# A change to a kernel

A Trainium2 kernel in raw Bass. Each change is traced through the code before it is run; then its result is given, and at the end why.

## The inputs

From the reference program:

~~~python
D_MODEL = 1024
BATCH = 1
SEQ = 512
DEPTH = 2
N_MIXERS = 2
N_MLA_LAYERS = (DEPTH + 1) // 2
N_DIL_LAYERS = DEPTH // 2
MLA_HEADS = 16
MLA_NOPE = 64
MLA_ROPE = 32
MLA_QK = MLA_NOPE + MLA_ROPE
MLA_V = 64
Q_LORA = 3 * D_MODEL // 8
KV_LORA = D_MODEL // 4
MLA_IN = Q_LORA + KV_LORA + MLA_ROPE
ROPE_THETA = 10000.0
Q_BLOCK = 128
DIL_GROUPS = ((128, 1), (512, 4), (2048, 16))
N_DIL_GROUPS = len(DIL_GROUPS)
DIL_HEADS = 16
DIL_HEAD_DIM = 64
DIL_IN = N_DIL_GROUPS * 3 * DIL_HEADS * DIL_HEAD_DIM
N_BUCKETS = 32
MAX_DISTANCE = 1024
D_FF = 4 * D_MODEL
N_MOD = 6
EPS = 1e-6
N_EVEN = (DEPTH + 1) // 2
N_ODD = DEPTH // 2
D_MIX = D_MODEL
A_DK = 128
A_DV = 128
A_WIDTH = D_MIX // 2
A_HEADS = A_WIDTH // A_DK
A_IN = 5 * A_WIDTH
HGRN_CHUNK = 32
B_DH = 64
B_WIDTH = D_MIX - A_WIDTH
B_HEADS = B_WIDTH // B_DH
DECAY_LORA = 64
AAA_LORA = 64
GATE_LORA = 128
B_SPLIT = (B_WIDTH, B_WIDTH, B_WIDTH, DECAY_LORA, DECAY_LORA, AAA_LORA, AAA_LORA, GATE_LORA)
B_IN = sum(B_SPLIT)
def setup_inputs(seed=0):
    out = dict(first_inputs(seed))
    for name, value in second_inputs(seed + 1).items():
        if name != "x":
            out[name + "_2"] = value
    return out
def setup_inputs(seed=0):
    import zlib
    import numpy as np
    out = dict(_drawn_inputs(seed))
    spreads = {}
    factors = {'norm_mix': 5.898,
     'mla_g_qa': 8.0,
     'mla_g_kva': 4.549,
     'mla_g_q': 8.0,
     'mla_g_k': 8.0,
     'dil_g_q': 8.0,
     'dil_g_k': 8.0,
     'final_g_2': 3.057}
    for name, (base, spread) in spreads.items():
        noise = np.random.default_rng([zlib.crc32(name.encode()), seed]).standard_normal(out[name].shape)
        drawn = base * np.exp(spread * noise) if base else spread * noise
        out[name] = jnp.asarray(drawn.astype(out[name].dtype))
    for name, factor in factors.items():
        out[name] = (out[name] * factor).astype(out[name].dtype)
    return out
~~~

## The kernel

This version passes the check below. Parts that the changes do not touch are left out, as marked.

~~~python
import math
from contextlib import ExitStack
from dataclasses import dataclass
import numpy as np
import concourse.bass as bass
from concourse import mybir
from concourse.alu_op_type import AluOpType as ALU
F32 = mybir.dt.float32
F32R = mybir.dt.float32r
I32 = mybir.dt.int32
ACT = mybir.ActivationFunctionType
AX = mybir.AxisListType
# ... lines 13 to 21 left out
HEADS = 16
# ... lines 23 to 98 left out
    def at(self, name, n):
        return n + self.base[name]
# ... lines 101 to 112 left out
class Kernel:
    def __init__(self, nc, ctx, ins, consts, out):
        self.nc, self.ctx, self.ins, self.consts, self.out = nc, ctx, ins, consts, out
        self.sg = Signals(nc, ctx)
# ... lines 117 to 155 left out
        at = self.pcol[name] + i
        return self.cols[:, at:at + n]
    def start(self):
        nc, sg, ins = self.nc, self.sg, self.ins
# ... lines 160 to 178 left out
        loads, at = [], 0
# ... lines 180 to 196 left out
        PAIRS = 8
# ... lines 198 to 200 left out
        before = lambda x: sum(chunks(g) for g, _ in tiles[:x])
# ... lines 202 to 208 left out
        with nc.Block() as block:
# ... lines 210 to 328 left out
            def _(pe):
# ... lines 330 to 370 left out
                pe.sem_inc(sg["unit_done"], 2)
                pe.sem_inc(sg["w_split"], 2)
                pe.sem_inc(sg["out_free"], KT)
        loads_in = [16 * EARLY // 2] * 2
        sg.passed(ada_used=EARLY, ada_in0=loads_in[0], ada_in1=loads_in[1], ada_sum=1, ada_acc=1)
        sg.over(rows_clear=1, x_in=16, const_in=16 * (len(RESIDENT) - len(first)), rows_in=16 * n_loads, cols_ready=6, sig_c=2,
                rows_T=6, x_T=KT, xT_ready=KT, pos_all=16, small_in=16, table_clear=1, table_in=16 * 20, ident_in=32,
                points=len(tiles), padded=1,
                bias_full=before(len(tiles)), bias_copied=before(len(tiles)), bias_stored0=16 * len(tiles) // 2,
                bias_stored1=16 * len(tiles) // 2)
# ... lines 381 to 386 left out
    def load_unit(self, sp, n, s, parts):
        sg = self.sg
        sp.wait_ge(sg["w_split"], sg.at("w_split", n + 1))
        for dst, src in parts:
            sp.dma_start(dst, src).then_inc(sg[f"w_in{s}"], 16)
    def stream_loads(self, sp, W, turns, halves=False):
# ... lines 393 to 405 left out
    def round_unit(self, eng, copy, n, in_slot, s, parts=1):
        sg = self.sg
        eng.wait_ge(sg[f"w_in{s}"], sg.at(f"w_in{s}", in_slot * (16 * parts)))
        eng.wait_ge(sg["unit_done"], sg.at("unit_done", n + 1))
# ... lines 410 to 417 left out
    def rest_unit(self, pool, n, s):
        sg = self.sg
        pool.wait_ge(sg["w_hi"], sg.at("w_hi", n + 1))
        self.nc.gpsimd.tensor_tensor(self.w_lo[:, s, :], self.w_raw[:, s, :], self.w_hi[:, s, :].bitcast(F32),
                                     ALU.subtract).then_inc(sg["w_split"], 1)
# ... lines 423 to 436 left out
    def unit_by_pass(self, pe, u, out, freed):
        sg = self.sg
# ... lines 439 to 448 left out
        last.then_inc(sg["unit_done"], 1)
# ... lines 450 to 460 left out
    def stream_products(self, pe, turns, normed=False):
        sg = self.sg
        def body(i, z):
            for u in range(UNITS):
                pe.wait_ge(sg["w_split"], sg.at("w_split", i * UNITS + (u + 1 + 2)))
                if normed and u < 2:
                    self.unit_by_pass(pe, u, lambda b: self.ps[:, z * TURN + b, :], lambda b: i * TURN + b + 1)
                    continue
                if normed:
                    pe.wait_ge(sg["h_split"], sg.at("h_split", 2 * u + 2))
                for b in range(TURN):
                    if u == 0:
                        pe.wait_ge(sg["out_free"], sg.at("out_free", i * TURN + b + 1))
                    for k in range(2):
                        last = self.three_passes(self.ps[:, z * TURN + b, :], u % 2, k * TURN * P + b * P, b, 2 * u + k,
                                                 u == 0 and k == 0, u == UNITS - 1 and k == 1)
                    if b == TURN - 1:
                        last.then_inc(sg["unit_done"], 1)
                    elif u == UNITS - 1:
                        last.then_inc(sg["out_full"], 1)
        self.by_turn(pe, turns, body)
    def stream_done(self, turns, parts=1, normed=False):
        n = UNITS * turns
        self.sg.passed(unit_done=n, w_in0=8 * n * parts, w_in1=8 * n * parts, w_hi=n, w_split=n,
                       out_full=(TURN - 1) * turns, out_free=TURN * turns)
        if normed:
            self.sg.passed(h_split=KT)
    def out_ready(self, eng, i, b):
        if b < TURN - 1:
            eng.wait_ge(self.sg["out_full"], self.sg.at("out_full", i * (TURN - 1) + b + 1))
        else:
            eng.wait_ge(self.sg["unit_done"], self.sg.at("unit_done", i * UNITS + UNITS + 2))
    def evacuate(self, eng, turns, op):
        def body(i, z):
            for b in range(TURN):
                self.out_ready(eng, i, b)
                op(i * TURN + b, self.ps[:, z * TURN + b, :]).then_inc(self.sg["out_free"], 1)
        self.by_turn(eng, turns, body)
    ADA_AT = 16 * 1024
    ADA_COLS = 6 * D
    def ada_acc(self, layer):
        return self.ring[:, 0:self.ADA_COLS] if layer == 0 else self.work(self.ADA_AT, (self.ADA_COLS,))
    def ada_slot(self, layer, s, n):
        home = self.h_free if layer == 0 else self.yT
        return home[:].rearrange("p k s -> p (k s)")[:, s * 2048:s * 2048 + n]
    def ada_source(self, layer, k, lo, n):
        if layer < 2:
            return self.ins["ada_w"][layer, bass.ts(k, P), lo:lo + n]
        return self.ins["ada_w_2"][layer - 2, lo // (3 * D), bass.ts(k, P), lo % (3 * D):lo % (3 * D) + n]
    def ada_sums(self, pe, bank, first=0, end=48, layer=0, signal=True):
        acc = self.ada_acc(layer)
        for m in range(first, end):
            last = self.nc.tensor.matmul(self.ps[:, bank, m:m + 1], acc[:, m * P:(m + 1) * P], self.c["ones"][:, 0:1],
                                         start=True, stop=True)
        if signal:
            last.then_inc(self.sg["ada_sum"], 1)
    def ada_bias(self, layer, bank, first=0, end=48):
        bias = self.col("ada_b", layer * 48, 48) if layer < 2 else self.col("ada_b_2", (layer - 2) * 48, 48)
        return self.nc.vector.tensor_tensor(self.mod[:, layer, first:end], self.ps[:, bank, first:end], bias[:, first:end], ALU.add)
    ADA_UNITS = [(k, 2048 * g) for g in range(3) for k in range(KT)]
    def ada_unit_load(self, sp, layer, n):
        k, lo = self.ADA_UNITS[n]
        if n >= 2:
            sp.wait_ge(self.sg["ada_used"], self.sg.at("ada_used", n - 1))
        for part in range(2 if layer >= 2 and lo < 3 * D < lo + 2048 else 1):
            if layer >= 2 and lo < 3 * D < lo + 2048:
                at, m = (lo, 3 * D - lo) if part == 0 else (3 * D, lo + 2048 - 3 * D)
            else:
                at, m = lo, 2048
            sp.dma_start(self.ada_slot(layer, n % 2, 2048)[:, at - lo:at - lo + m], self.ada_source(layer, k, at, m))\
                .then_inc(self.sg[f"ada_in{n % 2}"], 16)
    def ada_unit_add(self, v, layer, n):
        acc, b = self.ada_acc(layer), 0 if layer < 2 else 1
        k, lo = self.ADA_UNITS[n]
        loads = sum(16 * (2 if layer >= 2 and l < 3 * D < l + 2048 else 1) for _, l in self.ADA_UNITS[n % 2:n + 1:2])
        v.wait_ge(self.sg[f"ada_in{n % 2}"], self.sg.at(f"ada_in{n % 2}", loads))
        src, dst = self.ada_slot(layer, n % 2, 2048), acc[:, lo:lo + 2048]
        if k == 0:
            last = self.nc.vector.tensor_scalar(dst, src, self.cond[:, b, k:k + 1], None, ALU.mult)
        else:
            last = self.nc.vector.scalar_tensor_tensor(dst, src, self.cond[:, b, k:k + 1], dst, ALU.mult, ALU.add)
        last.then_inc(self.sg["ada_used"], 1)
        v.wait_ge(self.sg["ada_used"], self.sg.at("ada_used", n + 1))
    def ada_units_done(self, layer):
        loads = [sum(16 * (2 if layer >= 2 and l < 3 * D < l + 2048 else 1) for _, l in self.ADA_UNITS[s::2]) for s in range(2)]
# ... lines 546 to 552 stand in the diff
        dst = self.yT if split or layer is None else self.hT
        if layer is None:
            dst = self.hT
        gain = g if layer is None else self.gain
# ... lines 557 to 567 stand in the diff
            act.drain()
            nc.scalar.activation(self.rs[:], self.rs[:], ACT.Exp, scale=-0.5).then_inc(sg["rstd"], 1)
            if layer is not None:
                for k in range(KT):
# ... lines 572 to 579 stand in the diff
                pe.wait_ge(sg["squares"], sg.at("squares", k + 1))
                q = slice(32 * (k % 4), 32 * (k % 4) + 32)
                return nc.tensor.matmul(self.ps[q, bank, :], self.c["ones"][:, 0:32], self.yT[:, k, :],
                                        start=k < 4, stop=k >= 4)
            for k in range(4):
                part(k)
            if ada is not None:
                pe.wait_ge(sg["out_free"], sg.at("out_free", KT + 3))
                pe.wait_ge(sg["ada_acc"], sg.at("ada_acc", 1))
                self.ada_sums(pe, ada_bank, 0, 6, ada, False)
            for k in range(4, KT):
                last = part(k)
            last.then_inc(sg["parts"], 1)
            if ada is not None:
                self.ada_sums(pe, ada_bank, 6, 10, ada, False)
            pe.wait_ge(sg["parts_in"], sg.at("parts_in", 1))
            nc.tensor.matmul(self.ps[:, (bank + 1) % KT, :], self.c["ones"][:], self.yT[:, 0, :],
                             start=True, stop=True).then_inc(sg["sums"], 1)
            if ada is not None:
                self.ada_sums(pe, ada_bank, 10, 16, ada)
                if ada_end > 16:
                    pe.wait_ge(sg["out_free"], sg.at("out_free", 2 * KT))
                    self.ada_sums(pe, (bank + KT - 2) % KT, 16, ada_end, ada)
        @block.vector
        def _(v):
            v.wait_ge(sg["parts"], sg.at("parts", 1))
            nc.vector.tensor_copy(self.yT[:, 0, :], self.ps[:, bank, :]).then_inc(sg["parts_in"], 1)
            if ada is not None:
                v.wait_ge(sg["ada_sum"], sg.at("ada_sum", 1))
                self.ada_bias(ada, ada_bank, 0, 16)
                v.drain()
            if layer is not None:
                nc.vector.scalar_tensor_tensor(self.gain[:], self.mod[:, layer, 24 * sub + 8:24 * sub + 16],
                                               1.0, g, ALU.add, ALU.mult)
            v.wait_ge(sg["rstd"], sg.at("rstd", 1))
            v.drain()
            def rest(k):
                v.wait_ge(sg["shifted"], sg.at("shifted", k + 1))
                nc.vector.scalar_tensor_tensor(self.h_lo[:, k, :], dst[:, k, :], shift(k),
                                               self.h_hi[:, k, :].bitcast(F32), ALU.add, ALU.subtract)\
                    .then_inc(sg["h_split"], 1)
            for k in range(KT):
                nc.vector.scalar_tensor_tensor(dst[:, k, :], self.xT[:, k, :], gain[:, k:k + 1], self.rs[:],
                                               ALU.mult, ALU.mult).then_inc(sg["normed"], 1)
                if split and k >= 1:
                    rest(k - 1)
            if split:
                rest(KT - 1)
            if ada is not None and ada_end == 48:
                v.wait_ge(sg["ada_sum"], sg.at("ada_sum", 2))
                self.ada_bias(ada, (bank + KT - 2) % KT, 16, 48)
        sg.passed(squares=KT, parts=1, parts_in=1, sums=1, rstd=1, normed=KT, shifted=0 if layer is None else KT, out_free=KT)
        if ada is not None:
            sg.passed(ada_sum=2 if ada_end == 48 else 1, ada_acc=1)
    def first_row(self, act, r, units, parts, row):
        sg = self.sg
        act.wait_ge(sg[f"w_in{r}"], sg.at(f"w_in{r}", 16 * parts * (units // 2) + 16))
        act.wait_ge(sg["unit_done"], sg.at("unit_done", units + r + 1))
        self.act_copy(self.w_hi[:, r, :], self.w_raw[:, r, :]).then_inc(sg["w_hi"], 1)
        act.wait_ge(sg["made"], sg.at("made", r + 1))
        self.act_copy(self.h_hi[:, r, :], row).then_inc(sg["h_hi"], 1)
    def first_rest(self, v, r, row):
        sg = self.sg
        v.wait_ge(sg["h_hi"], sg.at("h_hi", r + 1))
        self.nc.vector.tensor_tensor(self.h_lo[:, r, :], row, self.h_hi[:, r, :].bitcast(F32), ALU.subtract)\
            .then_inc(sg["h_lo"], 1)
    def project_back(self, block, W, rhs, n_in, layer, sub, first_bank=0, made=None, ada=None, tail=None, act_rows=0, dve_rows=0):
        nc, sg = self.nc, self.sg
        src = W.rearrange("(k p) c -> k p c", p=P)
        per = n_in if n_in == KT else 2
        turns = n_in // per
        bank = lambda m: (m + first_bank) % KT
        def loop(eng, body, ends=False):
            if turns == 1:
                for j in range(per):
                    body(j, j == 0, j == per - 1, j, j // 2 + 1)
                return
            first = 1 if ends else 0
            if ends:
                for j in range(per):
# ... lines 660 to 667 left out
        def _(sp):
            if ada is None:
# ... lines 670 to 678 left out
        def _(act):
            def body(n, first, last, j, c):
                if isinstance(n, int) and n < act_rows:
                    return
                if tail is not None:
                    tail[0](act, n)
                self.round_unit(act, self.act_copy, n, c, j % 2)
                if made is not None and made(n, j) is not None:
# ... lines 687 to 693 left out
        def _(pe):
            def body(n, first, last, j, c):
                pe.wait_ge(sg["w_split"], sg.at("w_split", n + 1 + 2))
                pe.wait_ge(sg["h_lo"], sg.at("h_lo", n + 1))
                for m in range(KT):
# ... lines 699 to 701 left out
                    if m == KT - 1:
                        end.then_inc(sg["unit_done"], 1)
# ... lines 704 to 707 left out
        def _(v):
            def body(n, j):
                if tail is not None:
# ... lines 711 to 715 left out
            if ada is None:
# ... lines 717 to 727 left out
            for m in range(KT):
                if m < KT - 1:
                    v.wait_ge(sg["out_full"], sg.at("out_full", m + 1))
                else:
                    v.wait_ge(sg["unit_done"], sg.at("unit_done", n_in + 2))
# ... lines 733 to 735 left out
        sg.passed(unit_done=n_in, w_in0=8 * n_in, w_in1=8 * n_in, w_hi=n_in, w_split=n_in, out_full=KT - 1,
                  h_hi=n_in, h_lo=n_in)
        if ada is not None:
            self.ada_units_done(ada.layer)
    def mlp(self, block, layer, ada):
        nc, sg = self.nc, self.sg
# ... lines 742 to 793 left out
        sg.passed(made=tiles)
    def finish(self, block, src):
        nc, sg = self.nc, self.sg
# ... lines 797 to 828 left out
        nc, sg, ins = self.nc, self.sg, self.ins
# ... lines 830 to 978 left out
        sg.passed(squares_a=KT // 2, squares_v=KT // 2, sums=1, rstd=1, normed=KT, shifted=KT)
        sg.over(lat_full=6, lat_sq=5, lat_sums=2, rope_in=1, krot=1, lat_rstd=2, lat_in=5, v_full=8, v_out=8, mla_w_in=16 * KT,
                mla_w_v=32, mla_g=32, pos_in=16, angles=1)
# ... lines 982 to 1172 left out
        sg.passed(q_squared=HEADS, k_squared=HEADS, qk_sums=HEADS, qk_rstd=HEADS, qk_ready=HEADS, o_full=HEADS,
                  scores=HEADS * TT, probs=HEADS * TT, probs_T=HEADS * TT, probsT_in=HEADS * TT)
        self.turn_tokens(Otok, self.hT, lambda f: self.hT[:, f, :], lambda f, ps: ps, ada=(0, 16, 48))
        sg.over(late_in0=16 * HEADS // 2, late_in1=16 * HEADS // 2, late_used=HEADS, late_clear=1)
    def turn_tokens(self, tok, dst, out_view, in_view, ada=None):
        nc, sg = self.nc, self.sg
        with nc.Block() as block:
            @block.tensor
            def _(pe):
# ... lines 1182 to 1188 left out
                if ada is not None:
                    self.ada_sums(pe, 2, ada[1], ada[2], ada[0])
            @block.vector
            def _(v):
# ... lines 1193 to 1195 left out
                if ada is not None:
                    v.wait_ge(sg["ada_sum"], sg.at("ada_sum", 1))
                    self.ada_bias(ada[0], 2, ada[1], ada[2])
        sg.passed(turn_full=KT, turn_out=KT)
        if ada is not None:
# ... lines 1201 to 1207 left out
    def dilated(self):
        nc, sg, ins = self.nc, self.sg, self.ins
# ... lines 1210 to 1232 left out
        quarter = lambda w, n: w[:, n % 4 // 2, n % 2 * SEQ:(n % 2 + 1) * SEQ]
        PAIRS, SLOTS = HEADS // 2, 4
# ... lines 1235 to 1262 left out
        with nc.Block() as block:
            @block.sync
            def _(sp):
                def load(n):
                    kind, g, j, x = units[n]
                    raw = quarter(self.w_raw, n)
                    if n >= SLOTS:
                        sp.wait_ge(sg["w_split"], sg.at("w_split", n - SLOTS + 1 + 2))
# ... lines 1271 to 1312 left out
                for p in range(24):
# ... lines 1314 to 1329 left out
                    if p == 21:
                        sp.wait_ge(sg["w_split"], sg.at("w_split", len(units) + 2))
# ... lines 1332 to 1335 left out
                        sp.wait_ge(sg["unit_done"], sg.at("unit_done", len(units) + 2))
# ... lines 1337 to 1340 left out
            def _(pool):
# ... lines 1342 to 1363 left out
                def rest(n):
                    pool.wait_ge(sg["w_hi"], sg.at("w_hi", n + 1))
                    nc.gpsimd.tensor_tensor(quarter(self.w_lo, n), quarter(self.w_raw, n), quarter(self.w_hi, n).bitcast(F32),
                                            ALU.subtract).then_inc(sg["w_split"], 1)
# ... lines 1368 to 1384 left out
                for n in range(2):
                    pool.wait_ge(sg["w_hi"], sg.at("w_hi", len(units) + n + 1))
                    nc.gpsimd.tensor_tensor(self.w_lo[:, n, :], self.w_raw[:, n, :], self.w_hi[:, n, :].bitcast(F32),
                                            ALU.subtract).then_inc(sg["w_split"], 1)
            @block.tensor
            def _(pe):
                ident, blk = self.c["ident"][:], self.c["blk64"][:]
                at = [0]
                def begin(*unit):
                    n = at[0]
                    assert units[n] == unit, (n, units[n], unit)
                    pe.wait_ge(sg["w_split"], sg.at("w_split", n + 1 + 2))
                    at[0] += 1
                    return n
                def project(kind, p, x):
# ... lines 1400 to 1406 left out
                    for y in range(4):
# ... lines 1408 to 1410 left out
                        w_hi, w_lo = (quarter(w, n)[:, y * P:(y + 1) * P] for w in (self.w_hi, self.w_lo))
# ... lines 1412 to 1414 left out
                    last.then_inc(sg["unit_done"], 1)
                def values(some):
                    for _, g, m, _ in some:
# ... lines 1418 to 1421 left out
                        w_hi, w_lo = quarter(self.w_hi, n), quarter(self.w_lo, n)
# ... lines 1423 to 1428 left out
                        last.then_inc(sg["unit_done"], 1)
# ... lines 1430 to 1525 left out
            def _(act):
                at = [0]
                def round_to(end):
                    for n in range(at[0], min(end, len(units))):
                        slot = f"w_in{n % 4}"
                        act.wait_ge(sg[slot], sg.at(slot, 16 * (n // 4 + 1)))
                        if n >= SLOTS:
                            act.wait_ge(sg["unit_done"], sg.at("unit_done", n - SLOTS + 1 + 2))
                        nc.scalar.activation(quarter(self.w_hi, n), quarter(self.w_raw, n), ACT.Copy).then_inc(sg["w_hi"], 1)
                    at[0] = max(at[0], end)
                def rows_hi(g, ks):
                    r = DIL[g][1]
                    if g > 0:
                        act.wait_ge(sg["unit_done"], sg.at("unit_done", place[("q", g - 1, 7, 1)] + 3))
# ... lines 1540 to 1592 left out
                for p in range(24):
# ... lines 1594 to 1626 left out
                    if p == 22:
                        act.wait_ge(sg["unit_done"], sg.at("unit_done", len(units) + 2))
# ... lines 1629 to 1635 left out
            def _(v):
# ... lines 1637 to 1645 left out
                def raw(kind, p):
                    if p >= 24:
                        return
                    v.wait_ge(sg["unit_done"], sg.at("unit_done", place[(kind,) + divmod(p, 8) + (1,)] + 3))
# ... lines 1650 to 1680 left out
                def value_rows(g, n):
                    v.wait_ge(sg["unit_done"], sg.at("unit_done", filled(g, n) + 3))
# ... lines 1683 to 1779 left out
        sg.passed(unit_done=n, w_in0=16 * len(units[0::4]), w_in1=16 * len(units[1::4]), w_hi=n, w_split=n,
                  h_split=24, h_hi=24)
        sg.over(raw_q=24, raw_k=24, sq_q=24, sq_k=24, ss_q=24, ss_k=24, root_q=24, root_k=24, ready_q=24, ready_k=24,
                scores=32, added=64, maxed=64, probs=64, probs_T=64, probsT_in=64, pv=32, v_out=12, v_ready=6, o_out=24,
                o_stored=256, stats_T=3, stats_out=3, dil_g=192, bias_masked=48, bias_clear=2, lead=5, lead_e=2,
                w_in2=16 * len(units[2::4]), w_in3=16 * len(units[3::4]),
                **{f"bias_in{b}": bias_needed(31 if b >= 2 else 30, 0) for b in range(4)})
# ... lines 1787 to 1792 left out
    def dil_out(self, block, weight, layer):
        nc, sg = self.nc, self.sg
# ... lines 1795 to 1812 left out
        def _(act):
            def unit(n):
                self.round_unit(act, self.act_copy, n, n // 2 + 1, n % 2)
            for x in (fade, E[0:HEADS, 2, :]):
                act.wait_ge(sg["lse_c"], sg.at("lse_c", 1 if x is fade else 2))
# ... lines 1818 to 1822 left out
            for f in range(KT):
                act.wait_ge(sg["made"], sg.at("made", f + 1))
                self.act_copy(self.h_hi[:, f, :], self.hT[:, f, :]).then_inc(sg["h_hi"], 1)
                if f % 2 == 1 and f >= 3:
                    unit(f // 2 + 1)
            for n in range(5, KT):
                unit(n)
# ... lines 1830 to 1834 left out
        def _(pe):
# ... lines 1836 to 1847 left out
            for f in range(KT):
                spread(f + 3)
                if f % 2 == 0:
                    pe.wait_ge(sg["w_split"], sg.at("w_split", f // 2 + 1 + 2))
                pe.wait_ge(sg["h_lo"], sg.at("h_lo", f + 1))
                for m in range(half):
# ... lines 1854 to 1856 left out
                    if f % 2 == 1 and m == half - 1:
                        last.then_inc(sg["unit_done"], 1)
# ... lines 1859 to 1861 left out
            for u in range(half):
                n = half + u
                pe.wait_ge(sg["w_split"], sg.at("w_split", n + 1 + 2))
                for m in range(half):
# ... lines 1866 to 1868 left out
                    if m == half - 1:
                        last.then_inc(sg["unit_done"], 1)
# ... lines 1871 to 1873 left out
        def _(v):
# ... lines 1875 to 1921 left out
            for m in range(KT):
                if m % half < half - 1:
                    v.wait_ge(sg["out_full"], sg.at("out_full", m // half * (half - 1) + m % half + 1))
                else:
                    v.wait_ge(sg["unit_done"], sg.at("unit_done", KT // 2 * (m // half + 1) + 2))
                nc.vector.scalar_tensor_tensor(self.xT[:, m, :], self.ps[:, m, :], self.mod[:, layer, m + 16:m + 17],
                                               self.xT[:, m, :], ALU.mult, ALU.add).then_inc(sg["out_free"], 1)
        sg.passed(unit_done=KT, w_in0=8 * KT, w_in1=8 * KT, w_hi=KT, w_split=KT, out_full=2 * (half - 1),
                  h_hi=KT, h_lo=KT, made=KT)
        sg.over(lse_c=2, lse_e=2, den_full=1, den_inv=1, group_w=3, group_b=3 * KT, group_o=3 * KT, two_in=KT,
                **{f"o_back{x}": 64 for x in range(4)})
    def conv_ffn(self, block, layer, ada=None):
        nc, sg, ins = self.nc, self.sg, self.ins
# ... lines 1935 to 1941 left out
        def _(sp):
            if ada is None:
# ... lines 1944 to 1964 left out
        def _(v):
# ... lines 1966 to 1990 left out
            if ada is None:
# ... lines 1992 to 2020 left out
        sg.passed(convolved=FT2, gate_sig=FT2)
        self.project_back(block, ins["ffn_w_down_2"][l], lambda k: act_T[:, k, :], FT2, layer, 1, TURN * (TURNS % 2),
                          lambda n, j: sg.at("made", n + 1), ada, act_rows=2, dve_rows=2)
        sg.passed(made=FT2)
    def fourier_conv(self, block):
        nc, sg, ins = self.nc, self.sg, self.ins
# ... lines 2027 to 2055 left out
        def _(pe):
            for i in range(3):
                for u in range(UNITS):
                    pe.wait_ge(sg["w_split"], sg.at("w_split", i * UNITS + u + 1 + 2))
# ... lines 2060 to 2064 left out
                    for b in range(TURN):
# ... lines 2066 to 2070 left out
                        if b == TURN - 1:
                            last.then_inc(sg["unit_done"], 1)
# ... lines 2073 to 2128 left out
            for g in range(4):
                self.out_ready(act, 2, g)
                nc.scalar.activation(rows[:, g, :], self.ps[:, HOME[2] + g, :], ACT.Copy).then_inc(sg["dft_rows"], 1)
            for g in range(4):
                act.wait_ge(sg["spec_full"], sg.at("spec_full", g + 1))
                if g >= 1:
                    act.wait_ge(sg["four_full"], sg.at("four_full", g))
                for b in range(2):
                    last = nc.scalar.activation(spec[:, 2 * b:2 * b + 2, :],
                                                self.ps[:, 4 + b, :].rearrange("p (t c) -> p t c", t=2), ACT.Copy)
                last.then_inc(sg["spec_in"], 1)
                act.wait_ge(sg["four_full"], sg.at("four_full", g + 1))
                nc.scalar.activation(self.yT[:, g, :], self.ps[:, 6 + g % 2, :], ACT.Copy).then_inc(sg["four_out"], 1)
            for c in range(CT):
                act.wait_ge(sg["centred"], sg.at("centred", c + 1))
                nc.scalar.activation(sq[:, c, :], acc[:, c, :], ACT.Square).then_inc(sg["cv_sq"], 1)
        @block.vector
        def _(v):
            nc.vector.memset(wide[:], 0.0)
            v.drain()
            for c in range(CT):
                v.wait_ge(sg["gate_in"], sg.at("gate_in", c + 1))
                self.out_ready(v, 1, c)
                nc.vector.tensor_tensor(wide[:, c, PAD:PAD + SEQ], self.ps[:, HOME[1] + c, :], sq[:, c, :], ALU.mult)\
                    .then_inc(sg["wide_in"], 1)
            v.drain()
            for c in range(CT):
                nc.vector.tensor_scalar(acc[:, c, :], wide[:, c, 0:SEQ], self.col("dconv_w_2", c),
                                        self.col("dconv_b_2", c), ALU.mult, ALU.add)
            with v.Fori(1, FIRST_ON_PE) as tap:
                v.drain()
                for c in range(CT):
                    nc.vector.scalar_tensor_tensor(acc[:, c, :], wide[:, c, bass.ds(tap, SEQ)],
                                                   self.cols[:, bass.ds(tap * CT + (self.pcol["dconv_w_2"] + c), 1)],
                                                   acc[:, c, :], ALU.mult, ALU.add)
            v.drain()
            for c in range(CT):
                v.wait_ge(sg["taps_full"], sg.at("taps_full", c + 1))
                nc.vector.tensor_tensor(acc[:, c, :], acc[:, c, :], self.ps[:, c, :], ALU.add).then_inc(sg["conv_done"], 1)
            v.wait_ge(sg["cv_sums"], sg.at("cv_sums", 1))
            v.drain()
            for c in range(CT):
                nc.vector.scalar_tensor_tensor(acc[:, c, :], self.ps[:, 4, :], -1.0 / (CT * P), acc[:, c, :],
                                               ALU.mult, ALU.add).then_inc(sg["centred"], 1)
            v.wait_ge(sg["ada_sum"], sg.at("ada_sum", 2))
            self.ada_bias(3, 7, 16, 48).then_inc(sg["ada_rest"], 1)
            v.drain()
        n = 3 * UNITS
        sg.passed(unit_done=n, w_in0=8 * n, w_in1=8 * n, w_hi=n, w_split=n, out_full=3 * (TURN - 1), h_split=KT, ada_sum=2)
        def act_tail(act, n):
            if n == 2:
                nc.scalar.preload_act_table_set(LN_EXP)
                act.wait_ge(sg["cv_var"], sg.at("cv_var", 1))
                nc.scalar.activation(rstd, self.ps[:, 5, :], ACT.Ln, scale=1.0 / (CT * P), bias=self.eps[:, 1:2])
                act.drain()
                nc.scalar.activation(rstd, rstd, ACT.Exp, scale=-0.5).then_inc(sg["cv_rstd"], 1)
                nc.scalar.preload_act_table_set(SIGMOID)
            if n == 3:
                for c in range(CT):
                    act.wait_ge(sg["cv_normed"], sg.at("cv_normed", c + 1))
                    nc.scalar.activation(sq[:, c, :], acc[:, c, :], ACT.Sigmoid, bias=self.col("dconv_ln_b_2", c))\
                        .then_inc(sg["ln_sig"], 1)
        def dve_tail(v, n):
            if n == 2:
                v.wait_ge(sg["cv_rstd"], sg.at("cv_rstd", 1))
                for c in range(CT):
                    nc.vector.scalar_tensor_tensor(acc[:, c, :], acc[:, c, :], self.col("dconv_ln_g_2", c), rstd,
                                                   ALU.mult, ALU.mult).then_inc(sg["cv_normed"], 1)
            if n == 4:
                v.drain()
                for c in range(CT):
                    v.wait_ge(sg["ln_sig"], sg.at("ln_sig", c + 1))
                    nc.vector.scalar_tensor_tensor(self.yT[:, 4 + c, :], acc[:, c, :], self.col("dconv_ln_b_2", c), sq[:, c, :],
                                                   ALU.add, ALU.mult).then_inc(sg["made"], 1)
        self.project_back(block, ins["cd_w_out_2"][0], lambda f: self.yT[:, f, :], KT, 3, 0,
                          made=lambda n, j: sg.at("made", n - 3) if n > 3 else None, tail=(act_tail, dve_tail))
        sg.passed(made=CT)
        sg.over(ada_rest=1, dft_in=48, gate_in=CT, dft_rows=4, spec_full=4, diag_in=CT * ON_PE, wide_in=CT, taps_full=CT, spec_in=4,
                four_full=4, four_out=4, conv_done=CT, cv_sums=1, cv_sq=CT, cv_var=1, cv_rstd=1, centred=CT, cv_normed=CT, ln_sig=CT)
    def round_quarter(self, act, n):
# ... lines 2209 to 2219 stand in the diff
        W = ins["ab_w_in_2"][0]
        w_tile = W.rearrange("(k p) (t c) -> t p k c", p=P, c=P)
        w_wide = W.rearrange("(k p) c -> k p c", p=P)
        quarter = lambda w, n: w[:, n % 4 // 2, n % 2 * SEQ:(n % 2 + 1) * SEQ]
        p_out = self.work(0, (16, SEQ))
        at = 16 * SEQ
        tiles_at = lambda n, count: self.work(at + n * SEQ, (count, SEQ))
        blocks = lambda x: x.rearrange("p (b c) -> p b c", b=4)
        chunks = lambda x: x.rearrange("p (c t) -> p c t", t=CHUNK)
        St = [self.work(at + 2048 * d, (NCH, P)) for d in range(2)]
        iT = tiles_at(8, 4)
        qd = tiles_at(12, 4)
        keT, sT = ([blocks(tiles_at(16 + 2 * x, 2)[:, d, :]) for d in range(2)] for x in range(2))
        ki, ke, q = (tiles_at(20 + 2 * x, 2) for x in range(3))
        f, lf, cum = (self.tmp[:, 2 * x:2 * x + 2, :] for x in range(3))
        kv, g_sig = self.yT[:, 4:6, :], self.yT[:, 6, :]
        dec = lambda a, d: self.yT[:, 7, 32 * (a % 2) + 16 * d:32 * (a % 2) + 16 * d + 16]
        spare = p_out[:, 0, :]
        lb, oml = self.small[:, 0:4], self.small[:, 4:8]
        gam = self.small[:, 8:20].rearrange("p (l h) -> p l h", l=3)
        gmax, gsum = self.small[:, 20:24], self.small[:, 24:28]
        tot = [self.small[:, 32 + 16 * d:48 + 16 * d] for d in range(2)]
        omka, c0 = self.small[:, 96:100], self.small[:, 100:116]
        mu = lambda x, m: self.cols[:, self.pcol["rwkv_mu_2"] + 15 * x - 1 + m:self.pcol["rwkv_mu_2"] + 15 * x + m]
        head_tiles = lambda h: [("q", h), ("f", h, 0), ("f", h, 1), ("g", h)]
        mixes = [("r", m) for m in range(1, 16)]
        period_tiles = [head_tiles(1), head_tiles(2), head_tiles(3), mixes[:4], mixes[4:]]
        tiles = head_tiles(0) + [t for some in period_tiles for t in some]
        columns = {"q": lambda h: h, "f": lambda h, d: 4 + 4 * d + h, "g": lambda h: 16 + h, "r": lambda m: 19 + m}
        column = lambda t: columns[t[0]](*t[1:])
        FIRST = KT
        N = FIRST + 2 * len(tiles)
        start_of, n = [], FIRST + 2 * HN
        for some in period_tiles:
            start_of.append(n)
            n += 2 * len(some)
        order = {t: i for i, t in enumerate(tiles)}
        end_of = lambda t: FIRST + 2 * order[t] + 1
        bank_of = lambda t: order[t] % 2
# ... lines 2259 to 2265 stand in the diff
                else:
                    i, x = divmod(n - FIRST, 2)
                    sp.dma_start(raw.rearrange("p (k c) -> p k c", k=4), w_tile[column(tiles[i])][:, 4 * x:4 * x + 4])\
                        .then_inc(sg[f"w_in{n % 4}"], 16)
        @block.gpsimd
        def _(pool):
            for n in range(N):
                pool.wait_ge(sg["w_hi"], sg.at("w_hi", n + 1))
                nc.gpsimd.tensor_tensor(quarter(self.w_lo, n), quarter(self.w_raw, n), quarter(self.w_hi, n).bitcast(F32),
                                        ALU.subtract).then_inc(sg["w_split"], 1)
        @block.tensor
        def _(pe):
            at = [0]
            ident = self.c["ident"][:]
            def begin():
                n = at[0]
                at[0] += 1
                pe.wait_ge(sg["w_split"], sg.at("w_split", n + 1 + 2))
                return n
            def tokens(k):
                n = begin()
                pe.wait_ge(sg["shifted"], sg.at("shifted", k + 1 - KT))
                w_hi, w_lo = quarter(self.w_hi, n), quarter(self.w_lo, n)
                for b in range(TT):
                    t, out = slice(b * P, (b + 1) * P), self.ps[:, 2 + b, :]
                    nc.tensor.matmul(out, self.h_hi[:, k, t], w_hi, start=k == 0, stop=False)
                    nc.tensor.matmul(out, self.h_hi[:, k, t], w_lo, start=False, stop=False)
                pe.wait_ge(sg["h_split"], sg.at("h_split", k + 1))
                for b in range(TT):
                    last = nc.tensor.matmul(self.ps[:, 2 + b, :], self.h_lo[:, k, b * P:(b + 1) * P], w_hi, start=False,
                                            stop=k == KT - 1)
                last.then_inc(sg["unit_done"], 1)
            def evacuated(t):
                if t[0] == "f":
                    pe.wait_ge(sg["f_sig"], sg.at("f_sig", 2 * t[1] + t[2] + 1))
                elif t[0] == "r":
                    pe.wait_ge(sg["mix_in"], sg.at("mix_in", t[1]))
                else:
                    pe.wait_ge(sg[t[0] + "_in"], sg.at(t[0] + "_in", t[1] + 1))
            def halves(count):
                for _ in range(count):
                    n = begin()
                    i, x = divmod(n - FIRST, 2)
                    if x == 0 and i >= 2:
                        evacuated(tiles[i - 2])
                    for y in range(4):
                        k = 4 * x + y
                        w_hi, w_lo = (quarter(w, n)[:, y * P:(y + 1) * P] for w in (self.w_hi, self.w_lo))
                        nc.tensor.matmul(self.ps[:, i % 2, :], w_hi, self.h_hi[:, k, :], start=k == 0, stop=False)
                        nc.tensor.matmul(self.ps[:, i % 2, :], w_lo, self.h_hi[:, k, :], start=False, stop=False)
                        last = nc.tensor.matmul(self.ps[:, i % 2, :], w_hi, self.h_lo[:, k, :], start=False, stop=k == KT - 1)
                    last.then_inc(sg["unit_done"], 1)
            def steps(b, d):
                pe.wait_ge(sg["ket_in"], sg.at("ket_in", 2 * b + 2))
                pe.wait_ge(sg["masked"], sg.at("masked", 2 * b + 2))
                if d == 1:
                    pe.wait_ge(sg["states"], sg.at("states", 2 * b + 1))
                for c in range(NCH):
                    o = slice(32 * (c % 4), 32 * (c % 4) + 32)
                    last = nc.tensor.matmul(self.ps[:, 2 + c % 4, (c // 4) * P:(c // 4 + 1) * P], keT[d][o, c // 4, :],
                                            iT[o, c // 4, b * P:(b + 1) * P], start=True, stop=True)
                last.then_inc(sg["ds"], 1)
            def within(b):
                if b > 0:
                    pe.wait_ge(sg["y_out"], sg.at("y_out", b))
                for d in range(2):
                    for x in range(4):
                        nc.tensor.matmul(self.ps[:, 7, x * P:(x + 1) * P], iT[:, x, b * P:(b + 1) * P], sT[d][:, x, :],
                                         start=(d == 0 and x == 0), stop=False)
            def across(b, d):
                pe.wait_ge(sg["states"], sg.at("states", 2 * b + d + 1))
                for c in (range(1, NCH) if d == 0 else range(NCH - 1)):
                    o = slice(c * CHUNK, (c + 1) * CHUNK)
                    last = nc.tensor.matmul(self.ps[:, 7, o], St[d][:, c, :], qd[:, 2 * (b % 2) + d, o], start=False,
                                            stop=(d == 1 and c == NCH - 2))
                if d == 1:
                    last.then_inc(sg["o_full"], 1)
            def turn(a, d):
                pe.wait_ge(sg["keys"], sg.at("keys", 2 * a + d + 1))
                if d == 0 and a >= 2:
# ... lines 2346 to 2387 left out
        def _(act):
# ... lines 2389 to 2393 left out
            def forget(h, d):
                t = ("f", h, d)
                act.wait_ge(sg["unit_done"], sg.at("unit_done", end_of(t) + 3))
# ... lines 2397 to 2399 left out
            def gate(h):
                t = ("g", h)
                act.wait_ge(sg["unit_done"], sg.at("unit_done", end_of(t) + 3))
# ... lines 2403 to 2485 left out
        def _(v):
            tt, stt = nc.vector.tensor_tensor, nc.vector.scalar_tensor_tensor
            def done(t):
                v.wait_ge(sg["unit_done"], sg.at("unit_done", end_of(t) + 3))
# ... lines 2490 to 2582 left out
            v.wait_ge(sg["unit_done"], sg.at("unit_done", FIRST + 2))
# ... lines 2584 to 2624 left out
        sg.passed(unit_done=N, w_in0=16 * len(range(0, N, 4)), w_in1=16 * len(range(1, N, 4)), w_hi=N, w_split=N, h_split=KT, ada_sum=2)
        sg.over(w_in2=16 * len(range(2, N, 4)), w_in3=16 * len(range(3, N, 4)), f_sig=2 * HN, q_in=HN, g_in=HN, g_sig=HN,
                mix_in=15, f_in=2 * HN, lf_in=2 * HN, cum_in=2 * HN, exped=2 * HN, keys=2 * HN, ket=2 * HN, ket_in=2 * HN,
                score=2 * HN, masked=2 * HN, ds=2 * HN, states=2 * HN, o_full=HN, o_sq=HN, o_ss=HN, rstd=HN, y_out=HN,
                gamma_c=1, gamma_e=1)
    def rwkv(self):
        nc, sg, ins = self.nc, self.sg, self.ins
# ... lines 2632 to 2639 left out
        at = 16 * SEQ
# ... lines 2641 to 3194 left out
def build(nc, ins, consts, out):
    with ExitStack() as ctx:
# ... lines 3197 to 3201 left out
        with nc.Block() as block:
            k.project_back(block, ins["mla_w_o"][0], lambda f: k.hT[:, f, :], KT, 0, 0)
            k.norm_after(block, k.col("norm_mlp", 0, KT), 0, 1, 0, True, ahead=k.first_units())
# ... lines 3205 to 3207 left out
        with nc.Block() as block:
            k.dil_out(block, ins["dil_w_o"][0], 1)
            k.norm_after(block, k.col("norm_mlp", KT, KT), 1, 1, 0, True, ahead=k.first_units())
            k.mlp(block, 1, Ada(2, 12))
            k.norm_after(block, k.col("norm_g_2", 0, KT), 2, 0, 0, True, 2, ahead=k.first_quarters(), ada_end=22)
            k.recurrent(block)
        k.rwkv()
        with nc.Block() as block:
            k.project_back(block, ins["ab_w_out_2"][0], lambda f: k.yT[:, f, :], KT, 2, 0)
            k.norm_after(block, k.col("norm_g_2", KT, KT), 2, 1, 0, True, ahead=k.first_units(2))
            k.conv_ffn(block, 2, Ada(3, 16))
            k.norm_after(block, k.col("norm_g_2", 2 * KT, KT), 3, 0, TURN, True, 3, ahead=k.first_units(), ada_end=16)
            k.fourier_conv(block)
            k.norm_after(block, k.col("norm_g_2", 3 * KT, KT), 3, 1, 0, True, ahead=k.first_units(2))
# ... lines 3222 to 3240 left out
~~~

## The check

Each version is built for the chip and then run in the instruction-level simulator with its race detector on. The run must end, and the outputs must be finite and agree with the reference within bounds. A version can fail by a data race, a semaphore race, a deadlock, NaN or inf, wrong values, a read of memory that it has not written, or a refusal by the build. The simulator fills memory that was never written with NaN and refuses most reads of bytes that still belong to an earlier tile.

## Change 1, to the kernel above

~~~diff
--- before.py
+++ after.py
@@ -546,7 +546,7 @@
         self.sg.passed(ada_used=24, ada_in0=loads[0], ada_in1=loads[1])
     def first_units(self, parts=1):
         unit = [lambda act, n=n: self.round_unit(act, self.act_copy, n, n // 2 + 1, n % 2, parts) for n in range(3)]
-        return unit[0], {1: unit[1], 4: unit[2]}
+        return unit[:1], unit[1:2], {4: unit[2]}
     def norm_after(self, block, g, layer, sub, bank, split, ada=None, ahead=None, ada_end=48):
         nc, sg = self.nc, self.sg
         shift = lambda k: self.mod[:, layer, 24 * sub + k:24 * sub + k + 1]
@@ -557,11 +557,14 @@
         ada_bank = (bank + 2) % KT
         @block.scalar
         def _(act):
-            if ahead is not None:
-                ahead[0](act)
+            begun, between, among = ahead or ([], [], {})
+            for unit in begun:
+                unit(act)
             for k in range(KT):
                 act.wait_ge(sg["out_free"], sg.at("out_free", KT + k + 1))
                 nc.scalar.activation(self.yT[:, k, :], self.xT[:, k, :], ACT.Square).then_inc(sg["squares"], 1)
+            for unit in between:
+                unit(act)
             nc.scalar.preload_act_table_set(LN_EXP)
             act.wait_ge(sg["sums"], sg.at("sums", 1))
             nc.scalar.activation(self.rs[:], self.ps[:, (bank + 1) % KT, :], ACT.Ln, scale=1.0 / (32 * D), bias=self.eps[:, 0:1])
@@ -572,8 +575,8 @@
                     act.wait_ge(sg["normed"], sg.at("normed", k + 1))
                     nc.scalar.activation(self.h_hi[:, k, :] if split else dst[:, k, :], dst[:, k, :], ACT.Identity,
                                          bias=shift(k)).then_inc(sg["shifted"], 1)
-                    if ahead is not None and k in ahead[1]:
-                        ahead[1][k](act)
+                    if k in among:
+                        among[k](act)
         @block.tensor
         def _(pe):
             def part(k):
@@ -2209,11 +2212,11 @@
         sg = self.sg
         quarter = lambda w: w[:, n % 4 // 2, n % 2 * SEQ:(n % 2 + 1) * SEQ]
         act.wait_ge(sg[f"w_in{n % 4}"], sg.at(f"w_in{n % 4}", 16 * (n // 4 + 1)))
-        act.wait_ge(sg["unit_done"], sg.at("unit_done", n - 4 + 1 + 2 if n >= 4 else min(n, 1) + 1))
+        act.wait_ge(sg["unit_done"], sg.at("unit_done", n - 4 + 1 + 2 if n >= 4 else n // 2 + 1))
         self.nc.scalar.activation(quarter(self.w_hi), quarter(self.w_raw), ACT.Copy).then_inc(sg["w_hi"], 1)
     def first_quarters(self):
         quarter = [lambda act, n=n: self.round_quarter(act, n) for n in range(4)]
-        return quarter[0], {0: quarter[1], 1: quarter[2], 2: quarter[3]}
+        return quarter[:2], quarter[2:], {}
     def recurrent(self, block):
         nc, sg, ins = self.nc, self.sg, self.ins
         HN, SLOTS, PERIODS = 4, 4, 5
@@ -2259,7 +2262,7 @@
         @block.sync
         def _(sp):
             for n in range(N):
-                sp.wait_ge(sg["w_split"], sg.at("w_split", n - SLOTS + 1 + 2 if n >= SLOTS else min(n, 1) + 1))
+                sp.wait_ge(sg["w_split"], sg.at("w_split", n - SLOTS + 1 + 2 if n >= SLOTS else n // 2 + 1))
                 raw = quarter(self.w_raw, n)
                 if n < FIRST:
                     sp.dma_start(raw, w_wide[n, :, 12 * P:16 * P]).then_inc(sg[f"w_in{n % 4}"], 16)
~~~

### Trace

1. Hunks in order.
- `first_units`: returns `unit[:1], unit[1:2], {4: unit[2]}`. Unit 1's rounding moves from after shift 1 to after the squares. Touches `w_hi`/`w_raw` slot 1, `w_in1`, `unit_done`, `w_hi`.
- `norm_after`, ScalarE head: unpacks three groups; `begun` runs before the squares, `between` after them and before the `LN_EXP` preload.
- `norm_after`, shift loop: `if k in among`.
- `round_quarter`: the `unit_done` wait for n < 4 becomes `n // 2 + 1` (1, 1, 2, 2) from `min(n, 1) + 1` (1, 2, 2, 2).
- `first_quarters`: quarters 0 and 1 in `begun`, 2 and 3 in `between`, none among the shifts.
- `recurrent`, sync queue: the `w_split` wait for n < 4 becomes 1, 1, 2, 2. Touches `w_raw` halves and `w_in0..3`.

2. Counting. The start adds `pe.sem_inc(sg["unit_done"], 2)` and the same for `w_split`, and `passed` moves the bases by the work done. After a phase of n_in units, `at(..., 2)` is therefore met when all n_in are finished, and `at(..., 1)` when n_in-1 are, so only the last unit may be outstanding. `project_back` rounds with slot `j % 2`; the last unit n_in-1 is in slot 1 and unit n_in-2 in slot 0.

3. Bytes of the quarters. `quarter` is `w[:, n % 4 // 2, n % 2 * SEQ:(n % 2 + 1) * SEQ]`: quarters 0 and 1 are the halves of slot 0, quarters 2 and 3 those of slot 1. Does quarter 1's load overwrite raw data in use? It waits `w_split` at 1; unit n_in-2 in slot 0 has been subtracted by then, and that follows its rounding through `w_hi`. Slot 0 of `w_raw` is free. Quarters 2 and 3 wait 2, which covers unit n_in-1 in slot 1. For n = 4 the wait is 3, quarter 0's own split; for the last n it is N-2, quarter N-5, the previous user of those bytes. The raw bytes are safe.

4. Bytes of `w_hi`. Quarter 1 is rounded after `unit_done` at 1: the matrix engine has finished unit n_in-2, the last reader of slot 0. Quarters 2 and 3 wait for 2, the last reader of slot 1. `w_lo` is written by GpSimd after `w_hi` at n+1, which itself follows these waits. No buffer overlap arises here.

5. Semaphores of the loads. The completion semaphore is chosen by `sg[f"w_in{n % 4}"]`, not by the slot of the bytes. Quarter 1 uses slot 0 but increments `w_in1`. The previous user of `w_in1` is the down-projection of `mlp`: `round_unit(act, self.act_copy, n, c, j % 2)` waits `w_in1`, and `passed(... w_in0=8 * n_in, w_in1=8 * n_in ...)` confirms one 16 per odd unit. The last of these is unit n_in-1. Is its load complete, and its wait passed, when quarter 1's load is issued?

6. With the old wait, `w_split` at 2 meant that unit n_in-1 had been subtracted, thus rounded, thus its `w_in1` wait had been passed. With the new one, `w_split` at 1 means only that unit n_in-2 was subtracted. Take base B for `w_in1` after the phase:
- unit n_in-1's load takes `w_in1` from B-16 to B, and the wait before its rounding is for B;
- `load_unit` allowed it once `w_split` reached n+1 for n = n_in-1, that is when unit n_in-3 was subtracted; it may still be moving data;
- the sync queue then passes `w_split` at 1 after unit n_in-2's subtraction, issues quarter 0 on `w_in0`, then quarter 1 on `w_in1`.
Nothing in those waits involves `w_in1` reaching B. Both loads can be in flight on one semaphore, and the wait for B can be met partly by quarter 1's increments while part of slot 1 is still stale.

7. Does queue order close it? Both loads are issued from the sync queue. The Trainium skill's DMA page says that completion is not FIFO per issuing engine and that, with two DMAs in flight on one semaphore, the later one's early engine completions can fill the count. Issue order is thus no defence.

8. Does something else order them? Units are rounded in order on ScalarE: n_in-2 then n_in-1. The subtraction of n_in-2 needs only `w_hi` for n_in-2, which ScalarE gives before it waits for n_in-1's load. The matrix engine's waits for unit n_in-1 do not reach the sync queue before quarter 1's load. The phase before is `k.mlp(block, 1, Ada(2, 12))` in the same `block`, so no block end lies between. `norm_after` has no sync part, and `recurrent`'s `@block.sync` begins straight with the loop. The sync lines in `project_back` with `ada` set (670 to 678) are left out; the printed `ada_unit_load` waits only on `ada_used`, which says nothing of `w_in1` reaching B. The suspicion stands.

9. Quarter 0 by comparison: it increments `w_in0`, last used by unit n_in-2, whose subtraction is waited for. Quarters 2 and 3 use `w_in2`, `w_in3`, last used in `dilated`. Only n = 1 is exposed.

10. Could the new ScalarE order stall? `begun` quarter 1 needs its load and `unit_done` at 1, supplied by the previous projection. The squares wait `out_free`, supplied by VectorE. `between` needs `unit_done` at 2 and `w_split` at 2, both independent of the norm's sums. `parts_in` and `sums` do not wait on the quarters. No cycle forms.

11. `first_units` callers. Unit 1 waits `w_in1` at `1 * (16 * parts)` and `unit_done` at 2, all earlier work. `load_unit` gives it `w_split` at 2, so `w_in1` was consumed. Unit 2 remains at k = 4. The order of `w_hi` increments, 0, 1, 2, is kept, and the quarters keep 0 to 3. `Copy` precedes the `LN_EXP` preload and is filler in every table set. With `ahead` None, `([], [], {})` leaves the old behaviour.

12. Weighing. Buffers, order of `w_hi` increments and progress hold. The one relaxed wait that matters is n = 1 on the sync queue: it released `w_raw` correctly but also had kept `w_in1` to a single load in flight. The forecast is a semaphore race on `w_in1` between the last down-projection load and quarter 1; wrong values could follow only on some timings, and a race detector would object first.

Verdict before the run: it fails with a semaphore race (chance of passing: 6 in 100).

### Result

The version failed with a semaphore race.

~~~text
SemaphoreRace: SP (I-12181) increments semaphore 114:bias_copied from 2024 to 2040 and is not ordered after Activation (I-11710)'s wait for it >= 2024, which can be met by SP (I-11675) (incremented it to 2024) and also by this update: on hardware the wait may pass after either.
~~~

## Trying a fix

Step 6 found it: likely I-11675 is the last `mlp` unit's load, I-11710 its rounding's wait for 2024, and I-12181 quarter 1's load to 2040, with 114:bias_copied serving as `w_in1`. Quarter 1's load must follow that wait; `w_split` at 2 ensures it.

~~~diff
--- before.py
+++ after.py
@@ -2263,5 +2263,5 @@
         def _(sp):
             for n in range(N):
-                sp.wait_ge(sg["w_split"], sg.at("w_split", n - SLOTS + 1 + 2 if n >= SLOTS else n // 2 + 1))
+                sp.wait_ge(sg["w_split"], sg.at("w_split", n - SLOTS + 1 + 2 if n >= SLOTS else min(n, 1) + 1))
                 raw = quarter(self.w_raw, n)
                 if n < FIRST:
~~~

`w_split` at 2 follows the last unit's subtraction, hence its rounding and its wait on `w_in1`, so quarter 1's increment is ordered after that wait. The new ScalarE order and the relaxed `unit_done` wait stay. Quarter 1 in `begun` now needs that subtraction too, but the subtraction needs nothing from the norm, so no cycle forms. Counts are unchanged. The remaining risk is a left-out sync line that delays unit 1 in another phase. Chance of passing: 88 in 100.

The patched version passed the check.

The run confirms that, with quarter 1's load held to `w_split` 2, the check finds no other fault; the patched version was not run on a chip. The patch cures the fault. It gives up the earlier issue of quarter 1's load, so part of the change. Moving quarter 1 to another completion semaphore might keep that. The patch changes only the wait for n = 1, so the refused increment depended on that wait, which fits I-12181 as quarter 1's load and semaphore 114 as its `w_in1`. The mapping of the name `bias_copied` stays inferred, since `Signals` is left out.

The try says that quarter 1's load must follow that wait, which is too strict. Its increment would also be safe if it were ordered after the increments that the wait counted, those of the last unit's load. The relaxed wait gave neither order.

## Why change 1 failed

The rule is in the Trainium skill's DMA page: a DMA's engines finish independently, and two DMAs in flight on one semaphore can fill the count early. Before the change, `min(n, 1) + 1` held quarter 1's load until the last unit had been subtracted, and so until its load wait had passed. A chip could otherwise round a partly stale `w_raw` slot 1 (not run).

The trace in hindsight. The forecast of the trace was right, by the real cause. Steps 5 and 6 decided it and hold.

Step 11 puts one thing wrongly: unit 1's waits are "all earlier work". Its `w_in1` wait at `16 * parts` is met by unit 1's own new load; of the two, only `unit_done` at 2 is earlier work.

The unprinted sync lines doubted in step 8 supply no order, as the result shows. That the phase before ends in `project_back` rested on left-out lines of `mlp`. The patched version keeps the relaxed `round_quarter` wait and the new ScalarE order, and the check found no fault in them in that combination.

To carry over. When a wait before a DMA is relaxed because its buffer is free sooner, check separately that its increment is still ordered after each earlier wait on its completion semaphore, or after the increments which that wait counted, above all where buffer and semaphore are indexed differently, as with `n % 4 // 2` and `n % 4`.
